# A change to a kernel

A Trainium2 kernel in Tile. Each change is traced through the code before it is run; then its result is given, and at the end why.

## The inputs

From the reference program:

~~~python
D_MODEL = 1024
BATCH = 1
SEQ = 128
DEPTH = 2
DEC_BATCH = 1
DEC_SEQ = 512
PAST_LEN = 128
GRID_W = 64
N_MIXERS = 2
N_ATTN_LAYERS = (DEPTH + 1) // 2
N_REC_LAYERS = DEPTH // 2
N_HEADS = 16
N_KV_HEADS = 4
HEAD_DIM = D_MODEL // N_HEADS
AXIS_DIM = HEAD_DIM // 2
ATTN_WIDTH = N_HEADS * HEAD_DIM
KV_WIDTH = N_KV_HEADS * HEAD_DIM
Q_BLOCK = 128
ROPE_THETA = 10000.0
REC_EXPAND = 128
N_REC_HEADS = D_MODEL // REC_EXPAND
REC_DK = REC_EXPAND
REC_DV = D_MODEL // N_REC_HEADS
REC_KEY_WIDTH = N_REC_HEADS * REC_DK
REC_VAL_WIDTH = N_REC_HEADS * REC_DV
CHUNK = 16
NORM_EPS = 1e-6
LN_EPS = 1e-5
DEEPNORM_ALPHA = (2.0 * DEPTH) ** 0.25
DEEPNORM_BETA = (8.0 * DEPTH) ** -0.25
kernel_name = "hybrid_gqa_hgrn2_diffusion_step"
_drawn_inputs = setup_inputs
def setup_inputs(seed: int = 0) -> dict:
    key = jax.random.key(seed)
    ks = jax.random.split(key, 20)
    f32 = jnp.float32
    attn_in_w = 2 * ATTN_WIDTH + 2 * KV_WIDTH
    rec_in_w = 3 * REC_KEY_WIDTH + 2 * REC_VAL_WIDTH
    return {
        'x_prompt': jax.random.normal(ks[0], (BATCH, SEQ, D_MODEL), f32),
        'x_sample': jax.random.normal(ks[1], (DEC_BATCH, DEC_SEQ, D_MODEL), f32),
        'cache_k': jax.random.normal(ks[2], (DEC_BATCH, N_ATTN_LAYERS, PAST_LEN, N_KV_HEADS, HEAD_DIM), f32),
        'cache_v': jax.random.normal(ks[3], (DEC_BATCH, N_ATTN_LAYERS, PAST_LEN, N_KV_HEADS, HEAD_DIM), f32),
        'state_rec': 0.5 * jax.random.normal(ks[4], (DEC_BATCH, N_REC_LAYERS, 2, N_REC_HEADS, REC_DK, REC_DV), f32),
        'c': jax.random.normal(ks[5], (DEC_BATCH, D_MODEL), f32),
        'c_ctx': jax.random.normal(ks[6], (D_MODEL,), f32),
        'ada_w': 0.3 * D_MODEL ** -0.5 * jax.random.normal(ks[7], (DEPTH, D_MODEL, 3 * D_MODEL), f32),
        'ada_b': 0.02 * jax.random.normal(ks[8], (DEPTH, 3 * D_MODEL), f32),
        'attn_w_in': D_MODEL ** -0.5 * jax.random.normal(ks[9], (N_ATTN_LAYERS, D_MODEL, attn_in_w), f32),
        'attn_q_gain': 1.0 + 0.05 * jax.random.normal(ks[10], (N_ATTN_LAYERS, HEAD_DIM), f32),
        'attn_k_gain': 1.0 + 0.05 * jax.random.normal(ks[11], (N_ATTN_LAYERS, HEAD_DIM), f32),
        'attn_w_out': DEEPNORM_BETA * ATTN_WIDTH ** -0.5 * jax.random.normal(ks[12], (N_ATTN_LAYERS, ATTN_WIDTH, D_MODEL), f32),
        'rec_w_in': D_MODEL ** -0.5 * jax.random.normal(ks[13], (N_REC_LAYERS, D_MODEL, rec_in_w), f32),
        'rec_lower_bounds': 0.1 * jax.random.normal(ks[14], (DEPTH, 2, REC_KEY_WIDTH), f32),
        'rec_norm_gain': 1.0 + 0.05 * jax.random.normal(ks[15], (N_REC_LAYERS, REC_DV), f32),
        'rec_w_out': DEEPNORM_BETA * REC_VAL_WIDTH ** -0.5 * jax.random.normal(ks[16], (N_REC_LAYERS, REC_VAL_WIDTH, D_MODEL), f32),
        'ln_gain': 1.0 + 0.05 * jax.random.normal(ks[17], (DEPTH, D_MODEL), f32),
        'ln_bias': 0.02 * jax.random.normal(ks[18], (DEPTH, D_MODEL), f32),
    }
def setup_inputs(seed=0):
    import zlib
    import numpy as np
    out = dict(_drawn_inputs(seed))
    spreads = {}
    factors = {'cache_k': 8.0,
     'cache_v': 8.0,
     'state_rec': 8.0,
     'attn_q_gain': 8.0,
     'attn_w_out': 5.79,
     'rec_norm_gain': 28.04}
    for name, (base, spread) in spreads.items():
        noise = np.random.default_rng([zlib.crc32(name.encode()), seed]).standard_normal(out[name].shape)
        drawn = base * np.exp(spread * noise) if base else spread * noise
        out[name] = jnp.asarray(drawn.astype(out[name].dtype))
    for name, factor in factors.items():
        out[name] = (out[name] * factor).astype(out[name].dtype)
    return out
~~~

## The kernel

This version passes the check below. Parts that the changes do not touch are left out, as marked.

~~~python
import math
from collections import deque
from contextlib import ExitStack
import numpy as np
import concourse.bass as bass
import concourse.tile as tile
from concourse import mybir
from concourse._compat import with_exitstack
F32 = mybir.dt.float32
F32R = mybir.dt.float32r
U8 = mybir.dt.uint8
AF = mybir.ActivationFunctionType
ALU = mybir.AluOpType
AX = mybir.AxisListType
P = 128
D = 1024
KT = D // P
TS = 4
TT = 5
NT = TT * P
CW = 256
NH = 16
NKV = 4
HD = 64
RH = 8
GRID_W = 64
# ... lines 27 to 43 stand in the diff
D_ST = 3.0
D_OUT = 5.5
SLIP = 1.0
def view(t, off, dims):
    base = t[:]
    return bass.AP(base.tensor, base.offset + off, [list(base.ap[0])] + [list(d) for d in dims])
class Side:
    def __init__(self, *items):
        self.items = list(items)
    def step(self):
        while self.items:
            ready = self.items[0][2:]
# ... lines 56 to 63 left out
    def until(self, name):
        while any(i[0] == name for i in self.items):
            assert self.step()
    def finish(self):
        while self.step():
            pass
def weave(main, side, ratio):
    acc = 0.0
    for _ in main:
        acc += ratio
        while acc >= 1.0:
            acc -= 1.0
            side.step()
class Lane:
    def __init__(self):
        self.t, self.due, self.gens = 0.0, 0.0, deque()
    def add(self, gen):
# ... lines 81 to 96 left out
    def finish(self, left=0):
        while len(self.gens) > left:
            self.step()
def drain(gen):
    for _ in gen:
        pass
@with_exitstack
def hybrid_step(ctx: ExitStack, tc: tile.TileContext, a: dict, o: dict):
# ... lines 105 to 109 left out
    tiny = ctx.enter_context(pool("tiny", 4))
    rawp = ctx.enter_context(pool("rawp", 3))
# ... lines 112 to 115 left out
    def bank1(name):
        if "b1" not in pools:
            return bank2(name)[:, 0, :]
        return pools["b1"].tile([P, 512], F32, tag="b1", name=name)
    class Phase:
        def __init__(self, n2, n1):
            self.st = ExitStack()
            if n2:
                pools["b2"] = self.st.enter_context(pool("b2", n2, space=PSUM))
            pools.pop("b1", None)
            if n1:
                pools["b1"] = self.st.enter_context(pool("b1", n1, space=PSUM))
# ... lines 128 to 149 left out
    def rsqrt(out, in_, scale, eps):
        n = in_.shape[-1]
        t = tiny.tile([P, NKV * TT], F32, tag="rs", name="rs_t")
        nc.vector.tensor_scalar(t[:, :n], in_, scale, eps, ALU.mult, ALU.add)
        nc.gpsimd.tensor_tensor(out, t[:, :n], mhalf[:, :n], ALU.pow)
    ahead = deque()
    order = deque()
# ... lines 157 to 169 left out
                raw = (raw0 if start else rawp).tile([P, 1024], F32, tag="raw", name="raw")
# ... lines 171 to 175 left out
    def split_piece(hi, lo, src, lo_eng=None):
        pump()
        got, raw = ahead.popleft()
        assert got == src, (got, src)
        nc.scalar.copy(hi, raw)
        (lo_eng or nc.gpsimd).tensor_tensor(lo, raw, hi.bitcast(F32), ALU.subtract)
        pump()
    LEAD_LO = [(nc.gpsimd, nc.vector)[i] for i in LEAD]
    rings = []
    turn = {"whi": 0, "wlo": 0}
# ... lines 186 to 189 left out
    class Weights:
        def __init__(self, name, c, engs=None):
            self.h, self.l = [], []
            for i in range(2):
                hi = wtile([P, 1024], F32R, tag="whi", name="whi")
                lo = wtile([P, 1024], F32R, tag="wlo", name="wlo")
                split_piece(hi, lo, (name, c, i), engs and engs[i])
                self.h.append(hi[:].rearrange("p (k n) -> p k n", k=4))
                self.l.append(lo[:].rearrange("p (k n) -> p k n", k=4))
        def hi(self, k):
            return self.h[k // 4][:, k % 4, :]
        def lo(self, k):
            return self.l[k // 4][:, k % 4, :]
    def take(src):
        pump()
        got, raw = ahead.popleft()
# ... lines 206 to 213 left out
    def ada_mms(ps, layer, c, i):
        ada_part(ps, i, take((f"ada_w{layer}", c, i)))
    def ada_whole(ps, c):
        raw = take(("ada_w0", c))
        for i in range(2):
            ada_part(ps, i, raw[:, i * 1024:(i + 1) * 1024])
    def ada_row(ps, eng=nc.scalar.copy):
        row = rowp.tile([P, CW], F32, tag="row", name="row")
        eng(row, ps[:, :CW])
        return row
    def ada_out(layer, c, row):
        part, c4 = divmod(c, 4)
        lead = layer == 0 and part < 2
        ps = bank1("adaps2")
        for j in range(2):
            nc.tensor.matmul(ps[:, 2 * j:2 * j + 2], row[:, j * P:(j + 1) * P], sel, start=True, stop=True)
        src = ps[:, :4].rearrange("p (a b) -> p a b", a=2)
        first = layer * 3 * KT + (c if lead else part * KT + 2 * c4)
        bias = view(small, 18 + first, [[KT if lead else 1, 2], [0, 2]])
        if lead:
            nc.vector.tensor_tensor(shsc[0][:, :, c, :], src, bias, ALU.add)
            return None
        if part < 2:
            nc.vector.tensor_tensor(shsc[layer][:, part, 2 * c4:2 * c4 + 2, :], src, bias, ALU.add)
            return None
        gcol = gcol1[:, c4] if layer else tiny.tile([P, 2, 2], F32, tag="gc", name="gcol")[:]
        nc.vector.tensor_tensor(gcol, src, bias, ALU.add)
        return None if layer else lambda: spread(layer, c4, gcol)
    def spread(layer, c4, gcol):
        ps = bank1("gateps")
        for s in range(2):
            for j in range(2):
# ... lines 246 to 271 stand in the diff
            nc.tensor.matmul(ps[:, :320], w.hi(k)[:, c], hhi[:, k, t], start=(k == 0), stop=False)
            nc.tensor.matmul(ps[:, :320], w.hi(k)[:, c], hlo[:, k, t], start=False, stop=False)
            nc.tensor.matmul(ps[:, :320], w.lo(k)[:, c], hhi[:, k, t], start=False, stop=(k == KT - 1))
    def tok_gen(out, w, tt, hhi, hlo):
        t = slice(tt * P, (tt + 1) * P)
        for k in range(KT):
            nc.tensor.matmul(out, hhi[:, k, t], w.hi(k), start=(k == 0), stop=False)
            nc.tensor.matmul(out, hhi[:, k, t], w.lo(k), start=False, stop=False)
            nc.tensor.matmul(out, hlo[:, k, t], w.hi(k), start=False, stop=(k == KT - 1))
            if k % 4 == 3:
                yield
    def halves(t):
        return t.rearrange("p (a b) -> p a b", a=2)
    xd = [a["xs"][tt * P:(tt + 1) * P, :] for tt in range(TS)] + [a["xp"]]
    x1d = [dram.tile([P, D], F32, name=f"x1d{tt}") for tt in range(TT)]
    x1a = [dram.tile([P, D], F32, name=f"x1a{tt}") for tt in range(TT)]
    yd = [o["ys"][tt * P:(tt + 1) * P, :] for tt in range(TS)] + [o["yp"]]
    def pieces(name, c, n=2):
        return [(name, c, i) for i in range(n)]
# ... lines 291 to 308 stand in the diff
    gate = [None, None]
    left = ctx.enter_context(ExitStack())
    right = ctx.enter_context(ExitStack())
    def lpool(name, bufs):
        return left.enter_context(pool(name, bufs))
    def rpool(name, bufs):
        return right.enter_context(pool(name, bufs, side="right"))
    hp = lpool("hp", 1)
    hhi = hp.tile([P, KT, NT], F32R, tag="hhi", name="hhi")
    hlo = hp.tile([P, KT, NT], F32R, tag="hlo", name="hlo")
    gsp = lpool("gsp", 1)
    h32 = gsp.tile([P, KT, NT], F32, tag="gs", name="h32")
    gate[0] = gsp.tile([P, 2, D], F32, tag="gate", name="gate0")
    qtab = rpool("qtab", 1)
    cosq = qtab.tile([P, TS, HD], F32, name="cosq")
    sinq = qtab.tile([P, TS, HD], F32, name="sinq")
    gains = qtab.tile([P, 2, HD], F32, name="gains")
    qg, kg = gains[:, 0], gains[:, 1]
# ... lines 327 to 329 left out
    prep = pq.enter_context(pool("prep", 1))
    wb = ExitStack()
    wpb = wb.enter_context(pool("wpb", 2))
# ... lines 333 to 337 left out
    def bank_any(name):
# ... lines 339 to 344 left out
        return pop[0].tile([P, 512], F32, tag="po", name=name)[:] if n == 2 else bank1(name)[:]
# ... lines 346 to 350 left out
    with pool("xin", 1) as xin:
        rope = xin.tile([P, 2, TS, HD], F32, name="rope")
# ... lines 353 to 377 left out
        def kv_split(i):
            hi = wtile([P, 1024], F32R, tag="whi", name="kvhi")
            lo = wtile([P, 1024], F32R, tag="wlo", name="kvlo")
            split_piece(hi, lo, ("attn_kv", 0, i), LEAD_LO[i % 2])
            wkv.append((hi, lo))
        def kv_mms(ft, tts=range(TT)):
            hi, lo = (w[:, ft % 2 * 512:(ft % 2 + 1) * 512] for w in wkv[ft // 2])
# ... lines 385 to 391 left out
        for ft in range(KT):
# ... lines 393 to 396 left out
            row = ada_row(ps, nc.vector.tensor_copy)
# ... lines 398 to 408 left out
    gs = gsp.tile([P, KT, NT], F32, tag="gs", name="gs")
# ... lines 410 to 418 left out
    def load_values(c):
        vrep[c] = kvp.tile([P, 24, HD], F32, tag="vrep", name="vrep", bufs=2)
        for i in range(4):
            nc.gpsimd.dma_start(vrep[c][32 * i:32 * i + 32], vd[c].rearrange("s (j p) d -> p (s j) d", j=4))
    UNITS = ((0, 2), (2, 2), (4, 1))
    def heads4(t, n):
        return t.rearrange("p (n h d) -> p n h d", n=n, h=4)
    def squares(ps, n, ss):
        w = n * CW
        sq = prep.tile([P, 2 * CW], F32, tag="sq", name="sq")
        nc.scalar.activation(sq[:, :w], ps[:, :w], AF.Square)
        nc.vector.tensor_reduce(ss, view(sq, 0, [[HD, 4 * n], [1, HD]]), AX.X, ALU.add)
    def rms_stat(ps, n):
        ss = tiny.tile([P, 8], F32, tag="ss", name="ss")
        squares(ps, n, ss[:, :4 * n])
        rstd = tiny.tile([P, 8], F32, tag="rstd", name="rstd")
        rsqrt(rstd[:, :4 * n], ss[:, :4 * n], 1.0 / HD, NORM_EPS)
# ... lines 436 to 447 stand in the diff
        if tt0 == TS:
# ... lines 449 to 459 stand in the diff
        return r
    def split_k(r, n, col):
        s2 = prep.tile([P, 1024], F32R, tag="s2", name="s2", bufs=2)
        sl = rtab.tile([P, 2 * CW], F32R, tag="sl", name="sl", bufs=2)
        nc.scalar.copy(view(s2, 0, [[P, 4 * n], [HD, 2], [1, HD]]), view(r, 0, [[HD, 4 * n], [0, 2], [1, HD]]))
        nc.vector.tensor_tensor(view(sl, 0, [[HD, 4 * n], [1, HD]]), view(r, 0, [[HD, 4 * n], [1, HD]]),
                                view(s2, 0, [[P, 4 * n], [1, HD]]).bitcast(F32), ALU.subtract)
        def back():
            for i in range(n):
                ps, ps2 = bank_any("kps"), bank_any("kps2")
                pr, pr2 = ps.bitcast(F32R), ps2.bitcast(F32R)
                for kv in range(NKV):
                    s = i * 512 + kv * P
                    nc.tensor.transpose(pr[:, kv * P:(kv + 1) * P], s2[:, s:s + P], identr)
                for j in range(2):
                    s = i * CW + j * P
                    nc.tensor.transpose(pr2[:, j * P:(j + 1) * P], sl[:, s:s + P], identr)
                c = slice(col + i * P, col + (i + 1) * P)
                nc.scalar.copy(kk[:, :, c], ps.rearrange("p (a b) -> p a b", a=NKV))
                for e in range(2):
# ... lines 480 to 491 stand in the diff
            for h in range(4):
                s = i * 512 + h * P
                nc.tensor.transpose(pr[:, h * P:(h + 1) * P], s2[:, s:s + P], identr)
# ... lines 495 to 529 stand in the diff
        pst.close()
        pools["b2"] = ph.st.enter_context(pool("b2", 2, space=PSUM))
        pop.append(ph.st.enter_context(pool("pop", 1, space=PSUM)))
    pop = []
    def lead_in(att):
        backs = deque()
        ws = {0: first_w}
        def settle():
            while backs:
                backs.popleft()()
        rk = rtab.tile([P, NKV * TT], F32, name="rk")
        def k_stats():
            ss = rtab.tile([P, NKV * TT], F32, name="ssk")
            for tt0, m in UNITS:
                t = kr[tt0] = rtab.tile([P, m * CW], F32, tag=f"kr{tt0}", name="kr")
# ... lines 545 to 555 left out
        def k_rope(n):
            tt0, m = UNITS[n]
# ... lines 558 to 560 left out
        def k_split(n):
            tt0, m = UNITS[n]
# ... lines 563 to 569 left out
        def q_stats():
            ss = rtab.tile([P, NKV * TT], F32, name="ssq")
# ... lines 572 to 574 left out
        def q_job(n):
            tt0, m = UNITS[n]
            r = rope_apply(rms_apply(q0[n], m, rq, NKV * tt0), tt0, m, cosq, sinq, qg)
            back = q_split(r, tt0, m, 0, Xs[0], bank_any)
# ... lines 579 to 583 left out
        for n, (tt0, m) in enumerate(UNITS):
            ps = bank_any("pmm")
            for i in range(m):
                drain(tok_gen(ps[:, i * CW:(i + 1) * CW], w, tt0 + i, hhi, hlo))
# ... lines 588 to 598 left out
        later = [lambda n=n: q_job(n) for n in range(3)] + [lambda: backs.append(split_k(ck, 1, 0))]
# ... lines 600 to 603 left out
        for ch in range(6, 10):
            if ch < 9:
                ws[ch + 1] = Weights("attn_w_in", ch + 1, LEAD_LO)
            w = ws.pop(ch)
            for mt in range(2):
                for j, (t0, t1) in enumerate(HALVES):
                    ps = bank_any("gps")
                    feat_mms(ps, w, mt, j, hhi, hlo)
                    nc.scalar.activation(gs[:, 2 * (ch - 6) + mt, t0:t1], ps[:, :320], AF.Silu)
                    step += 1
                    if step % 2 or not later:
                        settle()
                    if step % 2 and later:
                        later.pop(0)()
                    if step > 16 - EARLY:
                        next(att)
    def score_mms(out, X, c, h, t0, k0, k1):
        nc.tensor.matmul(out, X[:, h, t0:t0 + P], kk[:, c, k0:k1], start=True, stop=False)
# ... lines 622 to 637 stand in the diff
    nprob = [-1]
    def prob_tile(name):
        ring = [p for p, n in probs for _ in range(n)]
        nprob[0] += 1
        p = ring[nprob[0] % len(ring)]
        return p.tile([P, NT], F32, tag="p", name=name, bufs=dict(probs)[p])
    def prompt_unit(c):
        st = {}
        def front():
            X = Xs[c]
            psc = bank2("pscp")
            for h in range(4):
                score_mms(psc[:, 0, h * P:(h + 1) * P], X, c, h, TS * P, 640, 768)
            nm = tiny.tile([P, 4], F32, tag="nm", name="nmp")
            nc.vector.tensor_reduce(nm, psc[:, 0, :].rearrange("p (a b) -> p a b", a=4), AX.X, ALU.max, negate=True)
            p = st["p"] = prob_tile("pp")
            su = tiny.tile([P, 4], F32, tag="su", name="sup")
            for h in range(4):
                nc.scalar.activation(p[:, h * P:(h + 1) * P], psc[:, 0, h * P:(h + 1) * P], AF.Exp,
                                     bias=nm[:, h:h + 1], accum_out=su[:, h:h + 1])
            def scale():
                rs = tiny.tile([P, 4], F32, tag="rc", name="rcp")
# ... lines 660 to 670 stand in the diff
                for e in range(2):
                    for i in range(4):
                        r = slice(32 * i, 32 * i + 32)
                        t = T[r, :512].rearrange("p (a e j q) -> p e j a q", a=2, e=2, j=4)[:, e, j]
                        out = pots[i][e * HD:(e + 1) * HD, P:P + HD].rearrange("p (a q) -> p a q", a=2)
                        nc.tensor.matmul(out, vrep[c][r, 20 + j, :], t, start=(j == 0), stop=(j == 3))
        def gated(pots):
            for i in range(4):
# ... lines 679 to 686 stand in the diff
            score_mms(sc[:, n, :320], Xs[c], c, h, a * P, k0, k1)
        nm = tiny.tile([P, 4], F32, tag="nm", name="nm")
        nc.vector.tensor_reduce(nm[:, 0:1], sc[:, :, :320], AX.XY, ALU.max, negate=True)
        p = prob_tile("p")
        su = tiny.tile([P, 4], F32, tag="su", name="su")
        nc.scalar.activation(halves(p[:]), sc[:, :, :320], AF.Exp, bias=nm[:, 0:1], accum_out=su[:, 0:1])
        def scale():
            rs = tiny.tile([P, 4], F32, tag="rc", name="rc")
            nc.vector.reciprocal(rs[:, 0:1], su[:, 0:1])
            nc.gpsimd.tensor_scalar(p, p, rs[:, 0:1], 1.0, ALU.mult, ALU.mult)
        def trans():
# ... lines 698 to 705 stand in the diff
            for j in range(20):
                for e in range(2):
                    for i in range(4):
                        r = slice(32 * i, 32 * i + 32)
                        out = pots[i][e * HD:(e + 1) * HD, :P].rearrange("p (a q) -> p a q", a=TS)
                        nc.tensor.matmul(out, vrep[c][r, j, :], T[e][r, :, 32 * j:32 * j + 32],
                                         start=(j == 0), stop=(j == 19))
            if prompt:
                prompt[0](pots)
        for i in range(4):
            gt = view(gs, (2 * c + pr) * NT + 32 * i, [[P, TS], [1, 32]])
# ... lines 717 to 749 stand in the diff
    sm = rpool("sm", 4)
    probs.append((sm, 1))
    xq.append(rpool("xq1", 1))
    lbr = const.tile([P, 2, 2, RH], F32, name="lbr")
    tc.keep_in_program_order(nc.scalar.dma_start(lbr, a["lb"]))
    lbt = const.tile([P, 2, RH], F32, name="lbt")
    omlb = const.tile([P, 2, RH], F32, name="omlb")
    mx = const.tile([P, 2, RH], F32, name="mx")
    nc.vector.tensor_tensor(mx, lbr[:, 0], lbr[:, 1], ALU.max)
    for i in range(2):
        nc.vector.tensor_tensor(lbr[:, i], lbr[:, i], mx, ALU.subtract)
    nc.scalar.activation(lbr, lbr, AF.Exp)
    nc.vector.tensor_tensor(mx, lbr[:, 0], lbr[:, 1], ALU.add)
    nc.vector.reciprocal(mx, mx)
    for i in range(2):
        nc.vector.tensor_tensor(lbr[:, i], lbr[:, i], mx, ALU.mult)
    nc.vector.tensor_tensor(lbt, lbr[:, 0], lbr[:, 1], ALU.add)
# ... lines 767 to 804 stand in the diff
    rings[:] = [wr]
    ph = Phase(4, 0)
    h1p = rpool("h1p", 1)
    h1lo = h1p.tile([P, KT, NT], F32R, tag="h1lo", name="h1lo")
    cs = ExitStack()
    lnp = cs.enter_context(pool("lnp", 1, side="right"))
    wob = cs.enter_context(pool("wob", 1, side="right"))
    def out_mms(ps, tt, nh, ghi, glo, ks=range(KT)):
        t = slice(tt * P, (tt + 1) * P)
        for k in ks:
            hi, lo = wo[nh, k // 2]
            nc.tensor.matmul(ps[:, nh, :], ghi[:, k, t], hi[:, k % 2, :], start=(k == 0), stop=False)
            nc.tensor.matmul(ps[:, nh, :], ghi[:, k, t], lo[:, k % 2, :], start=False, stop=False)
            nc.tensor.matmul(ps[:, nh, :], glo[:, k, t], hi[:, k % 2, :], start=False, stop=(k == KT - 1))
    class Norm:
        def __init__(self, layer, tt, ps=None):
            self.layer, self.tt = layer, tt
            self.ps = bank2("outp") if ps is None else ps
            if layer == 0:
                self.x = lnp.tile([P, D], F32, tag="x", name="x", bufs=2)
                nc.scalar.dma_start(self.x, xd[tt])
            else:
                self.x = resid.pop(tt)
            self.y = lnp.tile([P, D], F32, tag="y", name="y", bufs=2)
            self.st = tiny.tile([P, 2, 6], F32, tag="st", name="st")
        def half(self, nh):
            s = slice(nh * 512, (nh + 1) * 512)
            y = self.y[:, s]
            g = gate[self.layer][:, 1 if self.tt == TS else 0, s]
            nc.vector.tensor_tensor(y, self.ps[:, nh, :], g, ALU.mult)
            nc.vector.scalar_tensor_tensor(y, self.x[:, s], ALPHA, y, ALU.mult, ALU.add)
            nc.vector.bn_stats(self.st[:, nh, :], y)
        def finish(self):
            x, y = self.x, self.y
            mv = tiny.tile([P, 2], F32, tag="mv", name="mv")
            nc.vector.bn_aggr(mv, self.st[:].rearrange("p a b -> p (a b)"))
            rt = tiny.tile([P, 8], F32, tag="rstd", name="rstdl")
            rstd = rt[:, 0:1]
            rsqrt(rstd, mv[:, 1:2], 1.0, LN_EPS)
            for nh in range(2):
                s = slice(nh * 512, (nh + 1) * 512)
                if self.layer == 0:
                    nc.vector.tensor_scalar(y[:, s], y[:, s], mv[:, 0:1], rstd, ALU.subtract, ALU.mult)
                else:
                    nc.vector.scalar_tensor_tensor(x[:, s], y[:, s], mv[:, 0:1], lng[:, s], ALU.subtract, ALU.mult)
                    nc.vector.scalar_tensor_tensor(x[:, s], x[:, s], rstd, lnb[:, s], ALU.mult, ALU.add)
# ... lines 851 to 857 stand in the diff
    nc.scalar.dma_start(lnc, a["ln_c0"])
    modA = h1p.tile([P, KT, 2], F32, name="modA")
    modB = h1p.tile([P, KT, 2], F32, name="modB")
    nc.vector.tensor_tensor(modA, shsc[1][:, 1], view(lnc, 0, [[1, KT], [0, 2]]), ALU.mult)
    nc.vector.tensor_tensor(modB, shsc[1][:, 1], view(lnc, KT, [[1, KT], [0, 2]]), ALU.mult)
    nc.vector.tensor_tensor(modB, modB, shsc[1][:, 0], ALU.add)
    def h1_tile(tt, y):
        s = 1 if tt == TS else 0
# ... lines 866 to 868 left out
        t = slice(tt * P, (tt + 1) * P)
        for nh in range(2):
            h = lnp.tile([P, 512], F32, tag="h", name="h1", bufs=2)
# ... lines 872 to 884 left out
    def proj_gen(h, H, first):
        loc, wvg = {}, []
        def tiles():
            H["A"] = g2.tile([P, 4 * NT], F32, tag="A", name="A")
            H["T"] = g2.tile([P, 2 * NT], F32, tag="T", name="T")
# ... lines 890 to 892 left out
        def load(i, spare=None):
            if spare is None:
                hi = wr.tile([P, 1024], F32R, tag="whi", name="rhi")[:]
                lo = wr.tile([P, 1024], F32R, tag="wlo", name="rlo")[:]
            else:
                w = spare.tile([P, 2, 1024], F32R, tag="gate" if spare is gsp else "A", name="wspare")
                hi, lo = w[:, 0, :], w[:, 1, :]
# ... lines 900 to 907 left out
        def vg_mms(tt):
# ... lines 909 to 912 left out
            for k in range(KT):
                hi, lo = (w[:, k % 4, :] for w in wvg[k // 4])
# ... lines 915 to 919 left out
        def mms(i, j):
            ps, hi, lo = loc[i]
            t = slice(*HALVES[j])
            for k in range(KT):
                nc.tensor.matmul(ps[:, j, :320], hi[:, k, :], h1hi[:, k, t], start=(k == 0), stop=False)
                nc.tensor.matmul(ps[:, j, :320], hi[:, k, :], h1lo[:, k, t], start=False, stop=False)
                nc.tensor.matmul(ps[:, j, :320], lo[:, k, :], h1hi[:, k, t], start=False, stop=(k == KT - 1))
                if k % 4 == 3:
                    yield 1.6
# ... lines 929 to 938 left out
        def evac(i):
            pv = loc[i][0][:, :, :320]
            A, T, q = H["A"], H["T"], loc["q"]
# ... lines 942 to 951 left out
            s2 = g1.tile([P, NT], F32, tag="s2", name="s2")
# ... lines 953 to 963 left out
        for tt in range(TS):
# ... lines 965 to 980 left out
    H = {}
    first = proj_gen(0, H, True)
    next(first)
    norms = {}
    for tt, nh in ((0, 0), (1, 0), (0, 1), (1, 1), (2, 0), (2, 1), (3, 0), (3, 1), (4, 0), (4, 1)):
# ... lines 986 to 995 left out
    for _ in range(7):
# ... lines 997 to 1001 left out
    ghi = hp.tile([P, KT, NT], F32R, tag="hhi", name="ghi")
    glo = hp.tile([P, KT, NT], F32R, tag="hlo", name="glo")
# ... lines 1004 to 1013 left out
    def gla_gen(h, H):
        A, T, v, g = H["A"], H["T"], H["v"], H["g"]
# ... lines 1016 to 1108 left out
        on = g1.tile([P, NT], F32, tag="on", name="on")
        ss = tiny.tile([P, 8], F32, tag="ss", name="sso")
# ... lines 1111 to 1113 left out
        rstd = tiny.tile([P, 8], F32, tag="rstd", name="rstdo")
# ... lines 1115 to 1128 left out
    class Residual:
        def __init__(self):
            self.todo = deque((n, tt) for n in range(4) for tt in range(TT))
            self.live = []
            self.gb = None
# ... lines 1134 to 1154 left out
    for h in range(RH):
        H = {} if h else H
# ... lines 1157 to 1163 left out
    def tail_gen():
        gate[1] = g2.tile([P, 2, D], F32, tag="A", name="gate1")
        w1 = gsp.tile([P, 2, 1024], F32R, tag="gate", name="w1")
        slots = [w1[:, i, :] for i in range(2)]
        for _ in range(2):
            slots += [wr.tile([P, 1024], F32R, tag=t, name=t)[:] for t in ("whi", "wlo")]
        for tt in range(2):
            outs[tt] = bank2("outp")
        for n, (nh, i) in enumerate(OUT1):
            if n == 3:
                w2 = gsp.tile([P, 5, 1024], F32R, tag="gs", name="w2")
                w3 = h1p.tile([P, 5, 1024], F32R, tag="h1lo", name="w3")
                slots += [t[:, i, :] for t in (w2, w3) for i in range(5)]
            hi, lo = slots[2 * n], slots[2 * n + 1]
# ... lines 1178 to 1194 left out
    for tt in range(3):
        load_resid(tt)
    side = Side(("t", tail_gen()))
# ... lines 1198 to 1206 left out
    for tt in range(TT):
        norm = Norm(1, tt, outs.get(tt))
        for nh in range(2):
# ... lines 1210 to 1220 left out
def _constants():
# ... lines 1222 to 1227 left out
    cos = np.cos(np.concatenate([ar, ar, ac, ac], axis=-1))
    sin = np.sin(np.concatenate([ar, -ar, ac, -ac], axis=-1))
    rope = np.stack([cos, sin]).astype(np.float32).reshape(2, TS, P, HD).transpose(2, 0, 1, 3)
# ... lines 1231 to 1284 left out
~~~

## The check

Each version is built for the chip and then run in the instruction-level simulator with its race detector on. The run must end, and the outputs must be finite and agree with the reference within bounds. A version can fail by a data race, a semaphore race, a deadlock, NaN or inf, wrong values, a read of memory that it has not written, or a refusal by the build. The simulator fills memory that was never written with NaN and refuses most reads of bytes that still belong to an earlier tile. Tile gives a tile its slot at its first write; tiles of one tag take their slots in the order in which the code first writes them, while other ready work may be reordered; a deadlock over slots is found when the kernel is built.

## Change 1, to the kernel above

~~~diff
--- before.py
+++ after.py
@@ -27,17 +27,13 @@
 ROPE_THETA = 10000.0
 NORM_EPS = 1e-6
 LN_EPS = 1e-5
-ADA_CUT = (4, 8, 12)
 ALPHA = 4.0 ** 0.25
 HALVES = ((0, 320), (320, 640))
 RAW_AHEAD = 2
 LEAD = (1, 1)
 RAW_START = 6
 EARLY = 2
-D_SCALE = 2
-D_TRANS = 3
 SIDE_T = 2.2
-SIDE_B = 2.0
 D_GLA = 6.0
 D_LEV = 2.3
 D_KT = 2.0
@@ -246,26 +242,6 @@
                 col = bass.AP(gcol.tensor, gcol.offset + 2 * j + s, [list(gcol.ap[0]), [0, P]])
                 nc.tensor.matmul(ps[:, (2 * s + j) * P:(2 * s + j + 1) * P], col, ident, start=True, stop=True)
         nc.vector.tensor_copy(gate[layer][:, :, c4 * CW:(c4 + 1) * CW], ps[:].rearrange("p (a b) -> p a b", a=2))
-    def ada_gen(chunks):
-        todo, last = None, None
-        for l, c in chunks:
-            ps = bank1("adaps")
-            ada_mms(ps, l, c, 0)
-            if last:
-                last()
-            last = todo and ada_out(*todo)
-            yield
-            ada_mms(ps, l, c, 1)
-            yield
-            todo = (l, c, ada_row(ps))
-        if last:
-            last()
-        if todo:
-            last = ada_out(*todo)
-            yield
-            if last:
-                last()
-                yield
     def feat_mms(ps, w, mt, j, hhi, hlo):
         c, t = slice(mt * P, (mt + 1) * P), slice(*HALVES[j])
         for k in range(KT):
@@ -291,18 +267,25 @@
     PIECES = [(nh, i) for nh in range(2) for i in range(4)]
     OUT1 = [(nh, i) for i in range(4) for nh in range(2)]
     ADA = [(0, 8 + i) for i in range(4)] + [(1, i) for i in range(12)]
-    ADA_AT = (0,) + ADA_CUT + (len(ADA),)
-    ADA_B = [ADA[ADA_AT[n]:ADA_AT[n + 1]] for n in range(4)]
+    ADA_AT = ((6, 11, 14), (0, 5, 8, 13), (0, 5, 8, 13), (0, 4, 7, 11, 14))
+    WQ_AT = (10, 11)
+    WO_AT = (5, 6)
     def ada_pieces(part):
         return [p for l, c in part for p in pieces(f"ada_w{l}", c)]
     FIRST = set()
     for c in (0, 6, 7, 8, 9):
         order.extend(pieces("attn_w_in", c))
-    for c in range(3):
-        order.extend(pieces("attn_w_in", c + 1))
-        order.extend(ada_pieces(ADA_B[c]))
-    order.extend(ada_pieces(ADA_B[3]))
-    order.extend(("attn_w_out", nh, i) for nh, i in PIECES)
+    order.extend(pieces("attn_w_in", 1))
+    todo = list(ADA)
+    for c in range(NKV):
+        for s in range(17):
+            if c < 2 and s in WQ_AT:
+                order.append(("attn_w_in", c + 2, WQ_AT.index(s)))
+            if c == 3 and s in WO_AT:
+                order.append(("attn_w_out",) + PIECES[WO_AT.index(s)])
+            if s in ADA_AT[c]:
+                order.extend(ada_pieces([todo.pop(0)]))
+    order.extend(("attn_w_out", nh, i) for nh, i in PIECES[2:])
     order.extend(("rec_w_in", h, i) for h in range(RH) for i in range(5))
     order.extend(("rec_w_out", nh, i) for nh, i in OUT1)
     rest = list(order)
@@ -436,12 +419,12 @@
         return rstd
     def rms_apply(ps, n, rstd, off=0):
         w = n * CW
-        qn = prep.tile([P, 2 * CW], F32, tag="qn", name="qn")
+        qn = prep.tile([P, 2 * CW], F32, tag="qn", name="qn", bufs=2)
         tc.keep_in_program_order(
             nc.vector.tensor_tensor(view(qn, 0, [[HD, 4 * n], [1, HD]]), ps[:, :w].rearrange("p (h d) -> p h d", d=HD),
                                     view(rstd, off, [[1, 4 * n], [0, HD]]), ALU.mult))
         return qn
-    def rope_apply(qn, tt0, n, cos, sin, g, r=None):
+    def rope_apply(qn, tt0, n, cos, sin, g, r=None, eng=nc.vector):
         w = n * CW
         if r is None:
             r = prep.tile([P, 2 * CW], F32, tag="r", name="r")
@@ -449,11 +432,11 @@
             nc.vector.tensor_tensor(view(r, 0, [[HD, 4 * n], [1, HD]]), view(qn, 0, [[HD, 4 * n], [1, HD]]),
                                     view(g, 0, [[0, 4 * n], [1, HD]]), ALU.mult)
             return r
-        u = prep.tile([P, 2 * CW], F32, tag="u", name="u")
-        nc.vector.tensor_tensor(heads4(u[:, :w], n), heads4(qn[:, :w], n),
-                                view(sin, tt0 * HD, [[HD, n], [0, 4], [1, HD]]), ALU.mult)
-        nc.vector.tensor_tensor(heads4(r[:, :w], n), heads4(qn[:, :w], n),
-                                view(cos, tt0 * HD, [[HD, n], [0, 4], [1, HD]]), ALU.mult)
+        u = prep.tile([P, 2 * CW], F32, tag="sq", name="u")
+        eng.tensor_tensor(heads4(u[:, :w], n), heads4(qn[:, :w], n),
+                          view(sin, tt0 * HD, [[HD, n], [0, 4], [1, HD]]), ALU.mult)
+        eng.tensor_tensor(heads4(r[:, :w], n), heads4(qn[:, :w], n),
+                          view(cos, tt0 * HD, [[HD, n], [0, 4], [1, HD]]), ALU.mult)
         nc.vector.tensor_tensor(view(r, 0, [[32, 8 * n], [16, 2], [1, 16]]),
                                 view(r, 0, [[32, 8 * n], [16, 2], [1, 16]]),
                                 view(u, 16, [[32, 8 * n], [-16, 2], [1, 16]]), ALU.add)
@@ -480,12 +463,12 @@
                     r = slice(HD * e, HD * (e + 1))
                     nc.vector.tensor_copy(klo[r, e::2, c], ps2[r, :2 * P].rearrange("p (a b) -> p a b", a=2))
         return back
-    def q_split(r, tt0, n, odd, X, alloc):
+    def q_split(r, tt0, n, odd, X, alloc, eng=nc.vector):
         s2 = prep.tile([P, 1024], F32R, tag="s2", name="qs2", bufs=2)
         rv = view(r, 0, [[HD, 4 * n], [1, HD]])
         hv = view(s2, HD * odd, [[P, 4 * n], [1, HD]])
         nc.scalar.copy(hv, rv)
-        nc.vector.tensor_tensor(view(s2, HD * (1 - odd), [[P, 4 * n], [1, HD]]), rv, hv.bitcast(F32), ALU.subtract)
+        eng.tensor_tensor(view(s2, HD * (1 - odd), [[P, 4 * n], [1, HD]]), rv, hv.bitcast(F32), ALU.subtract)
         def back(i):
             pt = alloc("qps")
             pr = pt[:].bitcast(F32R)
@@ -495,35 +478,52 @@
             c0 = (tt0 + i) * P
             nc.scalar.copy(X[:, :, c0:c0 + P], pt[:].rearrange("p (a b) -> p a b", a=4))
         return back
-    def tok_unit(w, tt0, n, name):
-        ps = bank1(name)
-        for i in range(n):
-            yield from tok_gen(ps[:, i * CW:(i + 1) * CW], w, tt0 + i, hhi, hlo)
-        return ps
-    def q_gen(c, X):
-        w = Weights("attn_w_in", c, (nc.vector, nc.vector))
-        yield
-        yield
-        pend = None
-        for tt0, n in UNITS:
-            ps = yield from tok_unit(w, tt0, n, "qmm")
-            rstd = rms_stat(ps, n)
-            yield
-            if pend:
-                for i in range(pend[1]):
-                    pend[0](i)
-                    yield
-            else:
-                yield
-            yield
-            qn = rms_apply(ps, n, rstd)
-            r = rope_apply(qn, tt0, n, cosq, sinq, qg)
-            yield
-            pend = (q_split(r, tt0, n, c % 2, X, bank1), n)
-        yield
-        for i in range(pend[1]):
-            pend[0](i)
-            yield
+    class QProj:
+        def __init__(self, c):
+            self.c, self.w, self.ps, self.qn, self.sq, self.st, self.back = c, [], {}, {}, {}, {}, {}
+        def weight(self, i):
+            hi = wpb.tile([P, 1024], F32R, tag="whi", name="whi")
+            lo = wpb.tile([P, 1024], F32R, tag="wlo", name="wlo")
+            split_piece(hi, lo, ("attn_w_in", self.c, i), (nc.gpsimd, nc.vector)[i])
+            self.w.append([t[:].rearrange("p (k n) -> p k n", k=4) for t in (hi, lo)])
+        def half(self, tt, hf):
+            if hf == 0:
+                self.ps[tt] = bank1("qmm")
+            out, t = self.ps[tt][:, :CW], slice(tt * P, (tt + 1) * P)
+            hi, lo = self.w[hf]
+            for k in range(4):
+                f = 4 * hf + k
+                nc.tensor.matmul(out, hhi[:, f, t], hi[:, k, :], start=(f == 0), stop=False)
+                nc.tensor.matmul(out, hhi[:, f, t], lo[:, k, :], start=False, stop=False)
+                nc.tensor.matmul(out, hlo[:, f, t], hi[:, k, :], start=False, stop=(f == KT - 1))
+        def copy(self, tt):
+            u, i = divmod(tt, 2)
+            if i == 0:
+                self.qn[u] = prep.tile([P, 2 * CW], F32, tag="qn", name="qn", bufs=2)
+            nc.scalar.copy(self.qn[u][:, i * CW:(i + 1) * CW], self.ps.pop(tt)[:, :CW])
+        def square(self, u):
+            w = UNITS[u][1] * CW
+            self.sq[u] = prep.tile([P, 2 * CW], F32, tag="sq", name="sq")
+            nc.scalar.activation(self.sq[u][:, :w], self.qn[u][:, :w], AF.Square)
+        def stat(self, u):
+            n = 4 * UNITS[u][1]
+            ss = tiny.tile([P, 8], F32, tag="ss", name="ss")
+            nc.vector.tensor_reduce(ss[:, :n], view(self.sq[u], 0, [[HD, n], [1, HD]]), AX.X, ALU.add)
+            self.st[u] = tiny.tile([P, 8], F32, tag="rstd", name="rstd")
+            rsqrt(self.st[u][:, :n], ss[:, :n], 1.0 / HD, NORM_EPS)
+        def norm(self, u):
+            n = 4 * UNITS[u][1]
+            qn = view(self.qn[u], 0, [[HD, n], [1, HD]])
+            nc.vector.tensor_tensor(qn, qn, view(self.st[u], 0, [[1, n], [0, HD]]), ALU.mult)
+        def rope(self, u):
+            tt0, n = UNITS[u]
+            self.st[u] = rope_apply(self.qn[u], tt0, n, cosq, sinq, qg, None, nc.gpsimd)
+        def split(self, u):
+            tt0, n = UNITS[u]
+            self.back[u] = q_split(self.st[u], tt0, n, self.c % 2, Xs[self.c], bank1, nc.gpsimd)
+        def turn(self, u):
+            for i in range(UNITS[u][1]):
+                self.back[u](i)
     xq = [rpool("xq0", 1)]
     Xs = {0: xq[0].tile([P, 4, NT], F32R, tag="X", name="X0")}
     def open_rest():
@@ -622,16 +622,13 @@
         nc.tensor.matmul(out, X[:, h, t0:t0 + P], klo[:, c, k0:k1], start=False, stop=True)
     later = []
     def defer(n, fn):
-        if n == 0:
-            fn()
-        else:
-            later.append([n, fn])
+        later.append([n, fn])
     def tick():
-        due = [f for f in later if f[0] <= 1]
-        later[:] = [f for f in later if f[0] > 1]
         for f in later:
             f[0] -= 1
-        for _, fn in due:
+        due = [f for f in later if f[0] == 0]
+        later[:] = [f for f in later if f[0]]
+        for _, fn in reversed(due):
             fn()
     sm0 = rpool("sm0", 3)
     probs = [(sm0, 3)]
@@ -660,11 +657,11 @@
                 nc.vector.reciprocal(rs, su)
                 nc.gpsimd.tensor_tensor(view(p, 0, [[P, 4], [1, P]]), view(p, 0, [[P, 4], [1, P]]),
                                         view(rs, 0, [[1, 4], [0, P]]), ALU.mult)
-            defer(D_SCALE, scale)
+            defer(2, scale)
             def trans():
                 st["T"] = sm.tile([P, 512], F32, tag="Tp", name="Tp", bufs=1)
                 nc.vector.transpose(st["T"][:, :512], p[:, :512])
-            defer(D_TRANS, trans)
+            defer(3, trans)
         def apply(pots):
             T = st["T"]
             for j in range(4):
@@ -679,8 +676,6 @@
                 gt = view(gs, 2 * c * NT + TS * P + 32 * i, [[NT, 2], [1, 32]])
                 nc.vector.tensor_tensor(gt, pots[i][:, P:P + HD].rearrange("p (a q) -> p a q", a=2), gt, ALU.mult)
         return front, apply, gated
-    front_of = [0]
-    back_of = [0]
     def sample_front(c, h, a, T):
         sc = bank2("sc")
         for n, (k0, k1) in enumerate(HALVES):
@@ -698,8 +693,8 @@
             if a == 0:
                 T[h % 2] = sm.tile([P, TS, NT], F32, tag="T", name="T", bufs=3)
             nc.vector.transpose(T[h % 2][:, a, :], p)
-        defer(D_SCALE, scale)
-        defer(D_TRANS, trans)
+        defer(2, scale)
+        defer(3, trans)
     def sample_out(c, pr, T, prompt):
         with tc.high_priority():
             pots = [pop[0].tile([P, 512], F32, tag="po", name="pot")] + [bank1("pot") for _ in range(3)]
@@ -717,33 +712,106 @@
             nc.vector.tensor_tensor(gt, pots[i][:, :P].rearrange("p (a q) -> p a q", a=TS), gt, ALU.mult)
         if prompt:
             prompt[1](pots)
-    def att_gen(side):
+    def ada_item(l, c, at, plan):
+        cell = {}
+        def mms():
+            cell["ps"] = bank1("adaps")
+            for i in range(2):
+                ada_mms(cell["ps"], l, c, i)
+        def row():
+            cell["row"] = ada_row(cell["ps"])
+        def out():
+            cell["last"] = ada_out(l, c, cell["row"])
+        n = at + 3 if (at + 2) % 17 in AV_AT else at + 2
+        plan[at][2].append(mms)
+        plan[at + 1][0].append(row)
+        plan[n][2].append(out)
+        if l == 0:
+            plan[n + 1][2].append(lambda: cell["last"]())
+    AV_AT = (2, 10)
+    def make_plan():
+        plan = [([], [], []) for _ in range(17 * NKV + 8)]
+        def put(at, k, fn, *args):
+            plan[at][k].append(lambda: fn(*args))
+        for c in range(1, NKV):
+            q, b = QProj(c), 17 * (c - 1)
+            def fresh(c=c):
+                Xs[c] = xq[c % 2].tile([P, 4, NT], F32R, tag="X", name=f"X{c}")
+            if c == 1:
+                for i in range(2):
+                    put(2, 1, q.weight, i)
+                halves = {0: (3, 3), 1: (4, 4), 2: (5, 6), 3: (7, 8), 4: (9, 9)}
+                first = {0: 6, 1: 10, 2: 11}
+            else:
+                for i in range(2):
+                    put(b - 17 + WQ_AT[i], 1, q.weight, i)
+                halves = {0: (b - 5, b - 4), 1: (b - 3, b - 2), 2: (b + 3, b + 4), 3: (b + 5, b + 6), 4: (b + 7, b + 8)}
+                first = {0: b, 1: b + 8, 2: b + 10}
+            for tt, at in halves.items():
+                for hf in range(2):
+                    put(at[hf], 2, q.half, tt, hf)
+                put(at[1] + 1, 0, q.copy, tt)
+            for d, fn in enumerate((q.square, q.stat, q.norm, q.rope)):
+                for u, at in first.items():
+                    put(at + d, 1, fn, u)
+            put(first[0] + 4, 1, fresh)
+            for u, at in first.items():
+                put(at + 4, 1, q.split, u)
+                put(at + 5, 2, q.turn, u)
+        todo = list(ADA)
         for c in range(NKV):
-            front_of[0] = c
-            side.until(f"q{c}")
-            prompt = prompt_unit(c)
-            prompt[0]()
+            for at in ADA_AT[c]:
+                ada_item(*todo.pop(0), 17 * c + at, plan)
+        b = 17 * 3
+        put(b + 4, 0, prefetch)
+        for n, at in enumerate(WO_AT):
+            put(b + at, 1, wo_piece, 0, *PIECES[n], lambda: woa[0])
+        for k in range(6):
+            put(b + 4 + k, 1, split_gs, k)
+        return plan
+    def att_gen():
+        plan = None
+        for n in range(17 * NKV):
+            c, s = divmod(n, 17)
+            if s == 0:
+                T = [{}, {}]
+            if n == 2:
+                plan = make_plan()
+            if plan:
+                for fn in plan[n][0]:
+                    fn()
+            if s == 8:
+                prompt = prompt_unit(c)
+                prompt[0]()
+            else:
+                m = s - (s > 8)
+                sample_front(c, m // 4, m % 4, T[m // 8])
             tick()
+            if plan:
+                for fn in plan[n][1]:
+                    fn()
+            if s in AV_AT:
+                if s == AV_AT[1]:
+                    sample_out(c, 0, T[0], None)
+                elif c:
+                    sample_out(c - 1, 1, last[0], last[1])
+                    if c < 3:
+                        load_values(c + 1)
+            if s == 16:
+                last = (T[1], prompt[1:])
+            if plan:
+                for fn in plan[n][2]:
+                    fn()
             yield
-            for pr in range(2):
-                T = {}
-                for h in (2 * pr, 2 * pr + 1):
-                    for a in range(TS):
-                        sample_front(c, h, a, T)
-                        tick()
-                        yield
-                def out(c=c, pr=pr, T=T, prompt=prompt):
-                    sample_out(c, pr, T, None if pr else prompt[1:])
-                    if pr:
-                        back_of[0] = c + 1
-                        if c < 2:
-                            load_values(c + 2)
-                defer(D_TRANS + 1, out)
-        while later:
+        for n in range(17 * NKV, len(plan)):
             tick()
-            yield
-    side = Side()
-    att = att_gen(side)
+            for k in range(3):
+                for fn in plan[n][k]:
+                    fn()
+            if n == 17 * NKV + 2:
+                sample_out(3, 1, *last)
+        assert not later
+    att = att_gen()
     lead_in(att)
     wa.close()
     rings[:] = [wpb]
@@ -767,38 +835,30 @@
     nc.vector.tensor_tensor(lbt, lbt, lbr[:, 0], ALU.subtract)
     nc.vector.tensor_scalar(omlb, lbt, -1.0, 1.0, ALU.mult, ALU.add)
     wo = {}
+    def wo_piece(layer, nh, i, wpool):
+        hi = wpool().tile([P, 1024], F32R, tag=f"wohi{nh}{i}", name="wohi")
+        lo = wpool().tile([P, 1024], F32R, tag=f"wolo{nh}{i}", name="wolo")
+        wo[nh, i] = tuple(t[:].rearrange("p (k n) -> p k n", k=2) for t in (hi, lo))
+        split_piece(hi, lo, ("attn_w_out" if layer == 0 else "rec_w_out", nh, i), (nc.gpsimd, nc.vector)[i % 2])
     def wo_gen(layer, pieces, wpool):
         for nh, i in pieces:
-            hi = wpool.tile([P, 1024], F32R, tag=f"wohi{nh}{i}", name="wohi")
-            lo = wpool.tile([P, 1024], F32R, tag=f"wolo{nh}{i}", name="wolo")
-            wo[nh, i] = tuple(t[:].rearrange("p (k n) -> p k n", k=2) for t in (hi, lo))
-            split_piece(hi, lo, ("attn_w_out" if layer == 0 else "rec_w_out", nh, i), (nc.gpsimd, nc.vector)[i % 2])
+            wo_piece(layer, nh, i, lambda: wpool)
             yield
     def split_act(dst_hi, dst_lo, src, eng=None):
         nc.scalar.copy(dst_hi, src)
         (eng or nc.vector).tensor_tensor(dst_lo, src, dst_hi.bitcast(F32), ALU.subtract)
-    def split_gs(ks):
-        for k in ks:
-            split_act(hhi[:, k, :], hlo[:, k, :], gs[:, k, :], nc.gpsimd)
-            yield
+    def split_gs(k):
+        split_act(hhi[:, k, :], hlo[:, k, :], gs[:, k, :], nc.gpsimd)
     ws = ExitStack()
     woa, wr = [], []
-    def prefetch_gen():
+    def prefetch():
         wb.close()
         pq.close()
         wr.append(lpool("wr", 2))
         woa.append(ws.enter_context(pool("woa", 1)))
-        yield from wo_gen(0, PIECES[:2], woa[0])
-    def q_next(c):
-        Xs[c] = xq[c % 2].tile([P, 4, NT], F32R, tag="X", name=f"X{c}")
-        yield from q_gen(c, Xs[c])
-    for c in range(1, 4):
-        side.items.append((f"q{c}", q_next(c), lambda c=c: front_of[0] >= c - 1))
-        side.items.append(("a", ada_gen(ADA_B[c - 1])))
-    side.items.append(("a", ada_gen(ADA_B[3]), lambda: front_of[0] == 3))
-    side.items += [("w", prefetch_gen()), ("s", split_gs(range(6)), lambda: back_of[0] == 3)]
-    weave(att, side, SIDE_B)
-    side.finish()
+    E = mybir.EngineType
+    with tc.manual_schedule(engines={E.PE, E.DVE, E.Activation, E.Pool}):
+        drain(att)
     ph.close()
     right.close()
     wr = wr[0]
@@ -851,7 +911,8 @@
                     (nc.sync, nc.scalar)[nh].dma_start(yd[self.tt][:, s], x[:, s])
             if self.layer == 0:
                 nc.sync.dma_start(x1d[self.tt], y)
-    drain(split_gs(range(6, 8)))
+    for k in (6, 7):
+        split_gs(k)
     h1hi = gsp.tile([P, KT, NT], F32R, tag="gs", name="h1hi")
     drain(wo_gen(0, PIECES[2:], wob))
     lnc = h1p.tile([P, 2, KT], F32, name="lnc")
~~~

### Trace

1. Hunks in diff order.
 - Constants: ADA_CUT, D_SCALE, D_TRANS and SIDE_B go.
 - `ada_gen` goes.
 - `order` is rebuilt from ADA_AT, WQ_AT and WO_AT (raw DMA order).
 - `rms_apply`: tag qn gets bufs=2. `rope_apply`: u moves to tag sq and takes `eng`. `q_split` takes `eng`.
 - `q_gen` becomes `QProj` (wpb whi/wlo, b1 banks, qn, sq, r, s2).
 - `defer`/`tick` rewritten; D_SCALE/D_TRANS become 2/3; front_of/back_of go.
 - `ada_item`, `make_plan` and a 68-step `att_gen` replace the side queue.
 - `wo_piece`, `split_gs(k)` and `prefetch` become plain functions; the attention runs under `tc.manual_schedule` over four engines.
 - `split_gs` for 6 and 7 is called in a loop.

2. Raw order. `split_piece` asserts `got == src`. Does consumption match `order`? Step 2 runs `q.weight` for c=1, both halves, matching `pieces("attn_w_in", 1)`. Step 6 runs ADA item 0; step 10, weight(2,0); step 11, weight(2,1) in list 1, then the ADA matmuls in list 2; step 14, ADA. The order loop appends the weight before the ADA piece at equal s. For c=3, s=0 and 4 are ADA, 5 and 6 are wo pieces, then 7, 11, 14. ADA counts are 3+4+4+5 = 16 = len(ADA). Matches.

3. `tick`. A front at step n defers 2 and 3, and the tick of the same step decrements. Scale therefore runs at n+1 and transpose at n+2, after p(n+2) is written. Three p tiles are live: `probs` holds 3 slots, then 4. The ring changes between numbers 1 and 2; number 2 still takes sm0, and 3 takes sm. `trans` uses `sm`, first needed at step 2, after `sm = rpool("sm", 4)`. Steps 0 and 1 only reach a scale. Closed.

4. T, 3 slots. Heads 0 and 1 are fronted at s=0..7 and transposed by s=9; `sample_out(c, 0, ...)` is at s=10. Heads 2 and 3 are fronted at 9..16 and transposed by s=1 of the next c; their output is at s=2. The tick at s=2 first writes the next head 0: three live. Head 1 starts at s=6, after that release. At the end, front 67 transposes at 69 and `sample_out(3, 1, *last)` runs at 70. Tp is written at s=10 and read at the next s=2, one slot suffices.

5. b1 banks. is mended to: `sample_out` takes three `bank1` tiles, so a tile live across it in program order could jam. How many slots b1 has is left out; three is the least this call can use. c=1: tt2 is held from 5 to the copy in list 0 of 7, tt3 from 7 to 9, tt4 at 9 and copied at 10 list 0, before the output of step 10. c=2: tt0 12..14, tt1 14..16, tt2 20..22, tt3 22..24, tt4 24..26; outputs are at 19 and 27. c=3 shifts by 17. ADA banks are emptied in list 0 of the next step, and an `out` that would fall on an output step is moved by `if (at + 2) % 17 in AV_AT`. At step 15, tt1 plus two turn tiles make three. At step 30, tt0, two turn tiles and adaps make four in sequence, but the ACT copies of the turn tiles precede any ACT work that needs adaps, so adaps only waits. Closed.

6. QProj weights in wpb, 2 slots per tag. c=1 loads at 2 and is last read at 9; c=2 loads at 10 and 11 and is read to 25; c=3 loads at 27 and 28 and is read from 29. `prefetch` at 55 closes wpb and prep; the last prep use is turn at 49. Closed.

7. sq, one slot. For c=1, `first = {0: 6, 1: 10, 2: 11}`. Lists fill by d, so step 11 holds square(2) before stat(1). Does square(2) overtake the reader of sq(1)? square(2) is on ACT and waits for release; the reader is `tensor_reduce` on DVE. DVE work before it (the step-11 maximum, reciprocal, transpose) needs nothing after square(2) on ACT. If the manual schedule fixes each named engine's own order, this resolves. A single global order would jam, but nothing printed states one.

8. r, one slot. At step 14 the order is rope(2), then split(1). r(1) is read in split(1) by an ACT copy and a Pool subtract. If rope(2) wrote r on Pool, the write would wait for a later Pool instruction: a certain deadlock. Unit 2 is `(4, 1)`, so `tt0 == TS` and the branch uses `nc.vector.tensor_tensor` and returns. DVE waits, while ACT and Pool reach split(1). Their step-14 predecessors (exp, scale) need only the DVE maximum and reciprocal, emitted earlier in DVE order. The r add of unit 1 is at step 13. No cycle. For c=2 and 3 the unit starts are 8 and 2 apart: rope(1) at 28, split(1) at 29, rope(2) at 30.

9. sq for c=2: square(2) at 27, stat(2) at 28 in the d=1 pass, before rope(1) at 28 takes tag sq for u. Good. qn, two slots: c=1 units are written at 4, 7 and 10, with last reads at 9, 13 and 14; c=2 unit 0 starts at 14, making two live. s2, two slots: splits at 10, 14, 15; turns at 11, 15, 16. Closed.

10. X. `fresh` precedes split(0) in its list. X2's first write is at 22, after X0's last front at 16; X3's is at 39, after X1's at 33. X1 is complete at 16, X2 at 32.

11. Legality. The Trainium skill's page on PSUM bars GpSimd from PSUM. The Pool `eng` operands are qn, cos, sin, u, r and s2, all SBUF; copy from PSUM is `nc.scalar.copy`. norm reads qn in SBUF. u drops its 2 KiB and qn gains 2 KiB, so space is even.

12. vrep, gs and hhi. `load_values(2)` follows the output of c=0 at step 19; `load_values(3)` follows the output of c=1 at step 36. The old load of c+2 after c's output implies that 0 and 1 are loaded beforehand. `prompt[1:]` is (apply, gated), matching indices 0 and 1. split_gs 0..5 at 55..60 follows the c=2 output at 53, which gates both the sample and prompt columns; hhi's last projection read is at 42. The plan has 76 entries and the highest used is 67, so `assert not later` holds.

13. Front 0 is now a sample front at lead-in step 15, where it was the prompt. It reads X0 and key columns 0 to 639, the cached-key columns among them. The printed deferred jobs are three q jobs and one cache split at odd steps 1, 3, 5, 7; lines 600–603 are left out and may add some. The printed jobs settle well before 15.

14. Forecast. No fault follows from the printed lines. The riskiest access is r at step 14, closed by `if tt0 == TS:` moving that write to DVE; next is square(2) before stat(1), closed by their different engines. The remaining risk is a slot deadlock if the manual order is stricter than per engine. A pass is expected.

Verdict before the run: it passes the check (chance of passing: 69 in 100).

### Result

The version passed the check. It also gave the right result on a Trainium2 chip.

## Why change 1 passed

A near version deadlocked:

~~~text
DeadlockException: Deadlock detected!
Tile raw_2956 (needed by I-2957, InstDMACopy from kernel.py::167) is waiting for a slot of tag 'raw' (without tag= or offset=, a tile's tag is its name) of pool 'rawp' (bufs=3); all of that tag's slots are held by raw_2626, raw_2674, raw_2874.
Tile u_2860 (needed by I-2861, InstTensorTensor from kernel.py::436) is waiting for a slot of tag 'sq' of pool 'prep' (bufs=1); all of that tag's slots are held by sq_2668.
If the tiles on a line above must be live at the same time, raise bufs= for their tag or give some of them another tag.
  line 1342, in kernel: with tile.TileContext(nc) as tc:
~~~

From that version to this one:

~~~diff
--- before.py
+++ after.py
@@ -752,11 +752,9 @@
                     put(at[hf], 2, q.half, tt, hf)
                 put(at[1] + 1, 0, q.copy, tt)
+            for d, fn in enumerate((q.square, q.stat, q.norm, q.rope)):
+                for u, at in first.items():
+                    put(at + d, 1, fn, u)
+            put(first[0] + 4, 1, fresh)
             for u, at in first.items():
-                put(at, 1, q.square, u)
-                put(at + 1, 1, q.stat, u)
-                put(at + 2, 1, q.norm, u)
-                put(at + 3, 1, q.rope, u)
-                if u == 0:
-                    put(at + 4, 1, fresh)
                 put(at + 4, 1, q.split, u)
                 put(at + 5, 2, q.turn, u)
~~~

The likeliest break is the single slot of tag `sq` in `prep`, shared by the squares of one unit and the `u` of `rope_apply`. For c=2, `first = {0: b, 1: b + 8, 2: b + 10}` with b=17 puts `square(2)` at step 27, while step 28 holds both `stat(2)` and `rope(1)`. `stat(2)` is the last reader of the squares; `rope(1)` needs the slot for `u`.

The near version filled list 1 unit by unit, so `rope(1)` came before `stat(2)`. Under `tc.manual_schedule`, rope's Pool multiply waits for the slot. Its DVE add waits for `u` and stands ahead of the `tensor_reduce` that would free the slot. That closes a cycle. The message shows the slot half of it: `u_2860` waits for tag `sq`, held by `sq_2668`. The unit is not named; c=2 is likely, being first, and c=3 repeats the spacing. The `raw` line is likely the backlog behind it.

Here `for d, fn in enumerate((q.square, q.stat, q.norm, q.rope))` is the outer loop, so `stat(2)` at d=1 precedes `rope(1)` at d=3. The opposite pair, `square(2)` before `stat(1)` at step 11, is harmless: the square waits on Activation while the reduce advances on DVE. The slot rule comes from the message and the check, and the order of the calls from the code; that `tc.manual_schedule` holds each engine to that order is inferred.

The trace in hindsight. The forecast was right. Step 9 decided it: "stat(2) at 28 in the d=1 pass, before rope(1) at 28 takes tag sq for u" is the exact pair that the near version reversed. No step's conclusion recounts as false, but two reasons fall short. In step 12, `later` empties because the last transpose is due at step 69 and the ticks run to 75, not because the highest plan entry used is 67. Step 8's "need only" leaves out the list-0 copy of tt0 for c=2 at step 14, which also precedes `split(1)` on Activation; it waits for matmuls and a `qn` slot, not for `rope(2)`. Step 14 ranks `r` at step 14 and `square(2)` before `stat(1)` as the riskiest instead of step 9's pair. Step 7 left open whether the manual order is stricter than per engine; the pass shows that order does not jam here. Steps 5 and 13 rested partly on left-out lines (the b1 slot count, the rest of `later`); the pass settles both for this build. The chip run also gave the right result.

To carry over. When a hand-ordered schedule lets two uses share a one-slot tag, check within each step that the last reader of the old tile is emitted before any same-engine instruction that depends on the new tile.
